# A change to a kernel

A Trainium2 kernel in Tile. Each change is traced through the code before it is run; then its result is given, and at the end why.

## The reference

~~~python
import jax, jax.numpy as jnp
from jax import lax
import numpy as np
D_MODEL = 1024
BATCH = 1
SEQ = 256
DEPTH = 1
DEC_BATCH = 1
DEC_SEQ = 1024
PAST_LEN = 128
HEAD_DIM = 64
A_HEADS = 8
A_KV_HEADS = 2
A_WINDOW = 128
B_GROUPS = ((128, 1), (512, 4), (2048, 16))
B_HEADS_PER_GROUP = 4
B_HEADS = B_HEADS_PER_GROUP * len(B_GROUPS)
N_BIAS_HEADS = A_HEADS + B_HEADS
REL_BUCKETS = 32
REL_MAX_DISTANCE = 1024
D_FF = 4 * D_MODEL
A_Q = A_HEADS * HEAD_DIM
A_KV = A_KV_HEADS * HEAD_DIM
B_W = B_HEADS * HEAD_DIM
B_OUT = B_HEADS_PER_GROUP * HEAD_DIM
IN_COLS = A_Q + 2 * A_KV + 3 * B_W + 2 * D_MODEL
RMS_EPS = 1e-6
NEG_INF = -1e30
kernel_name = 'hybrid_gated_window_dilated_encoder'
def _rmsnorm(x, g):
    x32 = x.astype(jnp.float32)
    y = x32 * lax.rsqrt(jnp.mean(x32 * x32, axis=-1, keepdims=True) + RMS_EPS)
    return (y * g.astype(jnp.float32)).astype(x.dtype)
def _rel_bucket(rel):
    half = REL_BUCKETS // 2
    max_exact = half // 2
    n = np.abs(rel)
    large = max_exact + (np.log(np.maximum(n, 1) / max_exact)
                         / np.log(REL_MAX_DISTANCE / max_exact) * (half - max_exact)).astype(np.int32)
    large = np.minimum(large, half - 1)
    return (np.where(rel > 0, half, 0) + np.where(n < max_exact, n, large)).astype(np.int32)
def _banded_attention(q, k, v, n, dist_scale, bias_table, sink):
    b, L, H, dh = q.shape
    G = k.shape[2]
    r = H // G
    nb = -(-L // n)
    Lp = nb * n
    qb = jnp.pad(q, ((0, 0), (0, Lp - L), (0, 0), (0, 0))).reshape(b, nb, n, G, r, dh)
    kv_pad = ((0, 0), (n, Lp - L + n), (0, 0), (0, 0))
    kp = jnp.pad(k, kv_pad).reshape(b, nb + 2, n, G, dh)
    vp = jnp.pad(v, kv_pad).reshape(b, nb + 2, n, G, dh)
    kb = jnp.concatenate([kp[:, :-2], kp[:, 1:-1], kp[:, 2:]], axis=2)
    vb = jnp.concatenate([vp[:, :-2], vp[:, 1:-1], vp[:, 2:]], axis=2)
    s = jnp.einsum('bnqgrd,bnkgd->bngrqk', qb, kb).astype(jnp.float32) * (dh ** -0.5)
    rel = np.arange(3 * n)[None, :] - n - np.arange(n)[:, None]
    bias = bias_table.astype(jnp.float32)[_rel_bucket(rel * dist_scale)]
    bias = jnp.transpose(bias.reshape(n, 3 * n, G, r), (2, 3, 0, 1))
    kpos = np.arange(nb)[:, None] * n + np.arange(3 * n)[None, :] - n
    valid = (np.abs(rel) <= n)[None] & ((kpos >= 0) & (kpos < L))[:, None, :]
    logits = jnp.where(valid[None, :, None, None], s + bias, NEG_INF)
    m = jnp.max(logits, axis=-1)
    if sink is not None:
        sink_r = sink.astype(jnp.float32).reshape(G, r)[..., None]
        m = jnp.maximum(m, sink_r)
    p = jnp.exp(logits - m[..., None])
    denom = jnp.sum(p, axis=-1)
    if sink is not None:
        denom = denom + jnp.exp(sink_r - m)
    o = jnp.einsum('bngrqk,bnkgd->bnqgrd', p.astype(vb.dtype), vb).astype(jnp.float32)
    o = o / jnp.transpose(denom, (0, 1, 4, 2, 3))[..., None]
    o = o.reshape(b, Lp, H, dh)[:, :L].astype(q.dtype)
    lse = jnp.transpose(m + jnp.log(denom), (0, 1, 4, 2, 3)).reshape(b, Lp, H)[:, :L]
    return o, lse
def _to_residues(t, dil):
    b, S = t.shape[:2]
    t = jnp.moveaxis(t.reshape((b, S // dil, dil) + t.shape[2:]), 2, 1)
    return t.reshape((b * dil, S // dil) + t.shape[3:])
def _from_residues(t, dil):
    bd, L = t.shape[:2]
    t = jnp.moveaxis(t.reshape((bd // dil, dil, L) + t.shape[2:]), 1, 2)
    return t.reshape((bd // dil, L * dil) + t.shape[3:])
def _dilated_mixture(q, k, v, bias_b):
    b, S, _, dh = q.shape
    outs, lses = [], []
    for gi, (window, dil) in enumerate(B_GROUPS):
        hs = slice(gi * B_HEADS_PER_GROUP, (gi + 1) * B_HEADS_PER_GROUP)
        o, lse = _banded_attention(_to_residues(q[:, :, hs], dil), _to_residues(k[:, :, hs], dil),
                                   _to_residues(v[:, :, hs], dil), window // (2 * dil), dil,
                                   bias_b[:, hs], None)
        outs.append(_from_residues(o, dil))
        lses.append(_from_residues(lse, dil))
    alpha = jax.nn.softmax(jnp.stack(lses), axis=0)
    o = jnp.sum(alpha[..., None] * jnp.stack(outs).astype(jnp.float32), axis=0)
    return o.astype(q.dtype).reshape(b, S, B_OUT)
def _layer(x, rel_bias, g_mix, w_in, b_gate, w_branch_a, w_branch_b, w_out, sink, g_mlp, w_up, w_down):
    b, S, _ = x.shape
    h = _rmsnorm(x, g_mix)
    z = h @ w_in
    o1 = A_Q
    o2 = o1 + A_KV
    o3 = o2 + A_KV
    o4 = o3 + B_W
    o5 = o4 + B_W
    o6 = o5 + B_W
    qa = z[..., :o1].reshape(b, S, A_HEADS, HEAD_DIM)
    ka = z[..., o1:o2].reshape(b, S, A_KV_HEADS, HEAD_DIM)
    va = z[..., o2:o3].reshape(b, S, A_KV_HEADS, HEAD_DIM)
    qb = z[..., o3:o4].reshape(b, S, B_HEADS, HEAD_DIM)
    kb = z[..., o4:o5].reshape(b, S, B_HEADS, HEAD_DIM)
    vb = z[..., o5:o6].reshape(b, S, B_HEADS, HEAD_DIM)
    gates = jax.nn.sigmoid((z[..., o6:] + b_gate).astype(jnp.float32)).astype(x.dtype)
    gates = gates.reshape(b, S, 2, D_MODEL)
    o_a, _ = _banded_attention(qa, ka, va, A_WINDOW, 1, rel_bias[:, :A_HEADS], sink)
    o_b = _dilated_mixture(qb, kb, vb, rel_bias[:, A_HEADS:])
    merged = gates[:, :, 0] * (o_a.reshape(b, S, A_Q) @ w_branch_a) + gates[:, :, 1] * (o_b @ w_branch_b)
    x = x + merged @ w_out
    h = _rmsnorm(x, g_mlp)
    return x + jnp.square(jax.nn.relu(h @ w_up)) @ w_down
def _encoder(x, rel_bias, g_mix, w_in, b_gate, w_branch_a, w_branch_b, w_out, attn_sink, g_mlp, w_up, w_down, g_final):
    for l in range(DEPTH):
        x = _layer(x, rel_bias, g_mix[l], w_in[l], b_gate[l], w_branch_a[l], w_branch_b[l], w_out[l],
                   attn_sink[l], g_mlp[l], w_up[l], w_down[l])
    return _rmsnorm(x, g_final)
def setup_inputs(seed: int = 0) -> dict:
    key = jax.random.key(seed)
    ks = jax.random.split(key, 14)
    def nrm(k, shape, scale):
        return scale * jax.random.normal(k, shape, jnp.float32)
    return {
        'x_prompt': nrm(ks[0], (BATCH, SEQ, D_MODEL), 1.0),
        'x_sample': nrm(ks[1], (DEC_BATCH, DEC_SEQ, D_MODEL), 1.0),
        'rel_bias': nrm(ks[2], (REL_BUCKETS, N_BIAS_HEADS), 0.5),
        'g_mix': 1.0 + nrm(ks[3], (DEPTH, D_MODEL), 0.05),
        'w_in': nrm(ks[4], (DEPTH, D_MODEL, IN_COLS), D_MODEL ** -0.5),
        'b_gate': nrm(ks[5], (DEPTH, 2 * D_MODEL), 0.1),
        'w_branch_a': nrm(ks[6], (DEPTH, A_Q, D_MODEL), A_Q ** -0.5),
        'w_branch_b': nrm(ks[7], (DEPTH, B_OUT, D_MODEL), B_OUT ** -0.5),
        'w_out': nrm(ks[8], (DEPTH, D_MODEL, D_MODEL), D_MODEL ** -0.5),
        'attn_sink': nrm(ks[9], (DEPTH, A_HEADS), 0.5),
        'g_mlp': 1.0 + nrm(ks[10], (DEPTH, D_MODEL), 0.05),
        'w_up': nrm(ks[11], (DEPTH, D_MODEL, D_FF), D_MODEL ** -0.5),
        'w_down': nrm(ks[12], (DEPTH, D_FF, D_MODEL), D_FF ** -0.5),
        'g_final': 1.0 + nrm(ks[13], (D_MODEL,), 0.05),
    }
def reference(x_prompt, x_sample, rel_bias, g_mix, w_in, b_gate, w_branch_a, w_branch_b, w_out,
              attn_sink, g_mlp, w_up, w_down, g_final):
    y_prompt = _encoder(x_prompt, rel_bias, g_mix, w_in, b_gate, w_branch_a, w_branch_b, w_out,
                        attn_sink, g_mlp, w_up, w_down, g_final)
    y_sample = _encoder(x_sample, rel_bias, g_mix, w_in, b_gate, w_branch_a, w_branch_b, w_out,
                        attn_sink, g_mlp, w_up, w_down, g_final)
    return (y_prompt, y_sample)
_drawn_inputs = setup_inputs
def setup_inputs(seed=0):
    import zlib
    import numpy as np
    out = dict(_drawn_inputs(seed))
    spreads = {}
    factors = {'g_mix': 6.058, 'b_gate': 8.0, 'attn_sink': 8.0, 'g_mlp': 4.64}
    for name, (base, spread) in spreads.items():
        noise = np.random.default_rng([zlib.crc32(name.encode()), seed]).standard_normal(out[name].shape)
        drawn = base * np.exp(spread * noise) if base else spread * noise
        out[name] = __import__('jax').numpy.asarray(drawn.astype(out[name].dtype))
    for name, factor in factors.items():
        out[name] = (out[name] * factor).astype(out[name].dtype)
    return out
~~~

## The kernel

This version passes the check below. Parts that the changes do not touch are left out, as marked.

~~~python
from contextlib import ExitStack
import numpy as np
import concourse.bass as bass
import concourse.tile as tile
from concourse import mybir
from concourse._compat import with_exitstack
from concourse.masks import make_identity
F32 = mybir.dt.float32
F32R = mybir.dt.float32r
AF = mybir.ActivationFunctionType
ALU = mybir.AluOpType
P = 128
D = 1024
KC = D // P
# ... lines 15 to 21 left out
FF = 4 * D
# ... lines 23 to 29 left out
assert ROOT * ROOT * D == 1.0
# ... lines 31 to 79 left out
):
# ... lines 81 to 98 left out
    def slot(name, shape=(P, D), dt=F32):
        return slots.tile(list(shape), dt, name=name, tag="m", bufs=N_M)
    def wslot(name, shape=(P, D), dt=F32):
# ... lines 102 to 131 left out
        def at(self, k, t0, n, nk=1):
# ... lines 133 to 170 left out
    def prepare(shared=False):
        i = len(ready)
        while len(raws) <= i:
# ... lines 174 to 190 left out
    def weight(ahead=None):
        i = taken[0]
        taken[0] += 1
        while len(ready) < min(len(specs), i + 1 + (AHEAD if ahead is None else ahead)):
# ... lines 195 to 224 left out
    scr_x = [dram.tile([P, D], F32, name=f"scr_x{t}") for t in range(NT)]
# ... lines 226 to 279 left out
    def each(part, sub):
        hi, lo = part
# ... lines 282 to 288 left out
    def prompt(part, tag="pv", mid=None):
        ps = bank(tag)
        lefts = [(hp[k // 4][0][:, k % 4, :], hp[k // 4][1][:, k % 4, :]) for k in range(KC)]
        six(ps[:, :NP], lefts, each(part, None), True, True, mid)
        return ps
    def right_pair(cols, out, make=wslot, vector=False, step=KC):
# ... lines 295 to 302 left out
        def part(src, shape):
# ... lines 304 to 306 left out
        if vector:
            yield from part(raw[0], (P, KC, P))
# ... lines 309 to 313 left out
        if not vector:
            yield
            yield from part(raw[0], (P, KC, P))
        for src, shape in ((ta, (P, 2, 4, P)), (tb, (P, 2, 4, P)), (raw[1], (P, KC, P))):
            yield from part(src, shape)
# ... lines 319 to 391 left out
    def attention_b(make):
# ... lines 393 to 462 left out
        def part(s, x, h, W):
            return s[:, 0, P * x + HD * h : P * x + HD * h + HD] if W == HD else s[:, h, P * x : P * x + W]
        def biased(u):
            at = logits[u - u % 2]
            s = live[u] = make("s", (P, 2, 2 * P), n=3)
            for tile, x in spots(u):
# ... lines 469 to 472 left out
                for h in range(2):
                    nc.vector.tensor_tensor_reduce(part(s, x, h, W), at(u, x, h), b[:, h, :], 1.0, -3.0e38,
                                                   op0=ALU.add, op1=ALU.max, accum_out=m[:, h : h + 1])
                nc.vector.tensor_scalar(nm_b[:, places(tile)], m, -1.0, None, op0=ALU.mult)
        def exponentials(u):
            s = live[u]
            for tile, x in spots(u):
                W = tile[3][1]
                nm, l = nm_b[:, places(tile)], l_b[:, places(tile)]
                for h in range(2):
                    nc.scalar.activation(part(s, x, h, W), part(s, x, h, W), AF.Exp,
# ... lines 484 to 581 left out
    with ExitStack() as pre:
# ... lines 583 to 621 left out
        def load_hot(i):
            hots.append(slot("hot")[: BUCKETS + 1, :])
            n = min(D, NL - D * i)
            nc.sync.dma_start(hots[i][:, :n], hot[:, D * i : D * i + n])
# ... lines 626 to 633 left out
        def square(t):
# ... lines 635 to 638 left out
            nc.scalar.activation(sds[t], ss, AF.Sqrt, bias=eps, scale=1.0 / D)
# ... lines 640 to 801 left out
    if True:
# ... lines 803 to 810 left out
        def flush(all_=False):
            while stores and (all_ or stores[0][0] + 1 < ticks[0]):
# ... lines 813 to 968 left out
    if True:
# ... lines 970 to 980 left out
        def blocks_of(u, t):
            W = tiles[t][1]
# ... lines 983 to 1060 left out
        def merge():
# ... lines 1062 to 1083 left out
            for g in range(3):
                for b, sl in ((0, slice(0, 32)), (2, slice(32, 40))):
                    R = place(g, b)[3]
# ... lines 1087 to 1091 left out
            for g in (1, 2):
                for b, sl in ((0, slice(0, 32)), (2, slice(32, 40))):
                    R = place(g, b)[3]
# ... lines 1095 to 1119 left out
            def load(k):
# ... lines 1121 to 1123 left out
                R = place(g, 2 if b == 2 else 0)[3]
# ... lines 1125 to 1138 left out
            def ahead(k):
                nonlocal nxt
                while nxt < len(items) and (nxt <= k or sum(cost[k : nxt + 1]) <= 3):
# ... lines 1142 to 1148 left out
            for k, (one, i, g) in enumerate(items):
                ahead(k)
                for b in (0, 1) if one is None else (one,):
                    t0, n = (BLOCKS[b][0], 512) if b < 2 else (0, NP)
                    R = place(g, b)[3]
                    r, c = held[k] if one is None else (held[k][:, 0, :], held[k][:, 1, :])
                    if b not in merged:
                        merged[b] = slot("merged", (P, 2, n))
                    m = merged[b][:, i, :]
                    if not g:
                        nc.gpsimd.tensor_tensor(m, r, c, op=ALU.mult)
                    else:
                        q = slice(t0 // R, (t0 + n) // R) if one is None else slice(0, n // R)
                        part = c.rearrange("p (q r) -> p q r", r=R)[:, q]
                        nc.gpsimd.tensor_tensor(part, r.rearrange("p (r q) -> p q r", r=R)[:, q], part, op=ALU.mult)
                        c = c[:, t0 : t0 + n] if one is None else c
                        nc.gpsimd.tensor_tensor(m, m, c, op=ALU.add)
                    yield
                del held[k]
    mT = Wide("mT", KC, F32, ())
    def split_m(t, hh, out):
        n = 2 if hh else KC
        mhi = [qslot("mhi", (P, n, P), F32R) if hh else slot("mhi", (P, n, P), F32R) for _ in range(KC // n)]
        mlo = slot("mlo", (P, KC, P), F32R)
        for c in range(0, KC, 2):
            split(mhi[c // n][:, c % n : c % n + 2, :], mlo[:, c : c + 2, :], mT.at(c, P * t, P, 2))
            yield
        out += [(mhi[k // n][:, k % n, :], mlo[:, k, :]) for k in range(KC)]
    first_m, second_m, x2 = [], [], []
    def load_x2(t):
        x2.append(slot(f"x2_{t}"))
        nc.sync.dma_start(x2[t], x_rows(t))
    early_m = split_m(0, 0, first_m)
    if True:
        ob_hi, ob_lo = Wide("obhi", 2, F32R, ()), Wide("oblo", 2, F32R, ())
        o_hi, o_lo = Wide("ohi", 4, F32R, ()), Wide("olo", 4, F32R, ())
        banks_t = {}
        def high_b(b):
            ob_hi.block(b)
            ob_lo.block(b)
            nc.scalar.activation(ob_hi.t[b, 0], merged[b], AF.Copy)
        def low_b(b):
            nc.vector.tensor_tensor(ob_lo.t[b, 0], merged[b], ob_hi.t[b, 0].bitcast(F32), op=ALU.subtract)
        rows_o = {}
        def load_o(t):
            if t % 2 == 0:
                rows_o[t] = slot("o", (P, 4, 2, P))
                nc.sync.dma_start(rows_o[t], scr_o[t // 2])
        def turn_a(t):
            if t in (0, 4, 8):
                o_hi.block(t // 4)
                o_lo.block(t // 4)
            o = rows_o[t - t % 2][:, :, t % 2, :]
            nc.vector.tensor_tensor(o, o, wide_l[t // 2][:, :, P * (t % 2) : P * (t % 2) + P], op=ALU.mult)
            per = o_hi.per(P * t)
            parts = [(o_hi.at(k, P * t, P, per), o_lo.at(k, P * t, P, per), o[:, k : k + per, :])
                     for k in range(0, 4, per)]
            banks_t["a", t] = parts
            for hi, _, src in parts:
                nc.scalar.activation(hi, src, AF.Copy)
        def low_a(t):
            for hi, lo, src in banks_t.pop(("a", t)):
                nc.vector.tensor_tensor(lo, src, hi.bitcast(F32), op=ALU.subtract)
        def sums_a():
            sinks = nsink.unsqueeze(2).to_broadcast([P, AH, NT])
            nc.vector.tensor_tensor(nm_a, nm_a, sinks, op=ALU.subtract)
            nc.scalar.activation(nm_a, nm_a, AF.Exp)
            nc.vector.tensor_tensor(l_a, l_a, nm_a, op=ALU.add)
            nc.vector.reciprocal(l_a, l_a)
        def rows_a():
            ps, n = bank("mm", "tn"), AH * NT
            nc.tensor.transpose(ps[:n, :P], l_a.rearrange("p h t -> p (h t)"), ident)
            rows = qslot("o", (P, 2, P))[:n, 0, :]
            nc.vector.tensor_copy(rows, ps[:n, :P])
            a = scr_l1[:, :]
            nc.gpsimd.dma_start(bass.AP(a.tensor, a.offset, [[P, n], [1, P]]), rows)
        wide_l = {}
        def widen(t):
            r = wide_l[t // 2] = slot("wl", (P, 4, 2 * P))
            a = scr_l1[:, :]
            for h in range(2):
                nc.gpsimd.dma_start(r[HALVES[h]], bass.AP(a.tensor, a.offset + T * h + P * t, [[0, HD], [2 * T, 4], [1, 2 * P]]))
# ... lines 1231 to 1237 stand in the diff
            low_w()
            w_as[i] = weight(0)
        def load_gate(i):
# ... lines 1241 to 1250 stand in the diff
                c = jobs[i][2] + KC * (jobs[i][0] == "b")
                nc.scalar.activation(sgs[i], sgs[i], AF.Sigmoid, bias=bg[:, c : c + 1])
        load_h21()
        load_prompt(0, unit0[0])
        units[0] = unit0
        order = [(u, t) for u in range(4) for t in range(NT)]
        n = len(order)
        fill = logits()
        bias_1 = load_bias(1, lambda name, shape: a3(name, shape, 2))
        merges = merge()
        next(merges)
        steps_of(fill, 2)
        for j in range(0, n + 4, 2):
            if j == n:
                for i in range(8, 15):
                    load_gate(i)
            if j % 4 == 2 and 5 < j < n:
                values_of((order[j - 6], order[j - 4]))
            if j < n:
                scores(*order[j])
            if j % 4 == 0 and j:
                transposes(*order[j - 4])
            if j < n:
                next(fill)
                exponentials(*order[j])
                scores(*order[j + 1])
            else:
                steps_of(fill, 2 if j == n else 0)
                if j == n:
                    sums_a()
            if j % 4 == 0 and j:
                transposes(*order[j - 2])
            if j < n:
                if j in (n - 4, n - 2):
                    low_w() if j == n - 4 else low_b(0)
                next(fill, None)
                if j > 2:
                    steps_of(merges, 1 + j // 2 % 2)
                exponentials(*order[j + 1])
            if j == n - 4:
                high_b(0)
            if j < n and order[j][1] == 0 and order[j][0] < 3:
                u = order[j][0] + 1
                units[u] = load_unit(u), bias_1 if u == 1 else load_bias(u, lambda name, shape: a3(name, shape, 2))
            if j in (n - 8, n - 6):
                fetch()
            if j in (n - 6, n - 2):
                high_w()
            if j == n:
                low_w()
                w_bs = [weight(0), weight(0)]
                fetch()
                steps_of(merges, 2)
                for i in range(2):
                    open_gate(i)
            if j == n + 2:
                rows_a()
                widen(0)
                widen(2)
            if j in (n - 4, n - 2):
                for i in range(4):
                    load_gate(2 * (j - n + 4) + i)
            if j in (n - 4, n - 2):
                load_o(j - n + 4)
        run(merges)
        w_as = [None] * 4
        run(fill)
        side = {1: [(values_of, (order[n - 4], order[n - 2]))], 2: [(high_b, 1)], 3: [(low_b, 1)],
                8: [(turn_a, 0), (high_a, 0)], 9: [(turn_a, 1)], 10: [(weigh, 0), (high_b, 2)], 11: [(low_a, 0), (low_b, 2)],
                13: [(low_a, 1)], 15: [(turn_a, 2)], 17: [(turn_a, 3)], 18: [(high_a, 1)], 19: [(low_a, 2)],
                20: [(low_a, 3)], 22: [(weigh, 1), (turn_a, 8)], 24: [(turn_a, 9), (turn_a, 4)],
                25: [(low_a, 8), (turn_a, 5)], 26: [(low_a, 9), (turn_a, 6)], 27: [(low_a, 4), (turn_a, 7)],
                28: [(low_a, 5), (low_a, 6)], 29: [(low_a, 7)], 33: [(high_a, 2), (weigh, 2)], 35: [(high_a, 3), (weigh, 3)]}
        side_loads = {8: [(widen, 8)], 10: [(load_o, 8)], 14: [(widen, 4)], 16: [(load_o, 4)],
# ... lines 1325 to 1332 stand in the diff
                fetch()
            if i > 41:
                load_x2(i - 42)
            open_gate(i + 2)
            for f, t in side.get(i, ()):
                f(t)
            if i in (38, 40, 42, 46):
                prepare()
            hi, lo = w_bs[c // 4] if x == "b" else w_as[c // 2]
            per, src = (4, (ob_hi, ob_lo)) if x == "b" else (2, (o_hi, o_lo))
            cols = slice(P * (c % per), P * (c % per) + P)
            ps = bank("mm")
            run(mm3(ps[:, :n], [((hi[:, k, cols], lo[:, k, cols]), tuple(y.at(k, t0, n) for y in src))
                                for k in range(2 if x == "b" else 4)]))
            if (b, 0) not in mT.t:
                mT.block(b)
            m, sg = mT.at(c, t0, n), sgs.pop(i)
            if x == "b":
                nc.vector.tensor_tensor(m, ps[:, :n], sg, op=ALU.mult)
            else:
                nc.vector.tensor_tensor(sg, ps[:, :n], sg, op=ALU.mult)
                nc.vector.tensor_tensor(m, m, sg, op=ALU.add)
            if i > len(jobs) - 6:
                next(early_m, None)
        run(split_m(1, 0, second_m))
        last.close()
    att_pool.close()
    for t in range(len(x2), NT):
        load_x2(t)
    hp_raw = {}
    raws_h = {}
    def turn_prompt(t, tags=("pt", "pt")):
        if not hp_raw:
            for i in range(2):
                hp_raw[i] = slot("praw", (P, 4, NP))
        cols = slice(P * (t - 8), P * (t - 7))
        banks = turned(t, tags)
        yield
        for h in range(2):
            nc.scalar.activation(hp_raw[h][:, :, cols], banks[h], AF.Copy)
    def split_prompt():
        for h in range(2):
            hp[h] = slot("phi", (P, 4, NP), F32R), slot("plo", (P, 4, NP), F32R)
            split(*hp[h], hp_raw.pop(h))
    def turn_sample(t):
        half, cols = t // 4, slice(P * (t % 4), P * (t % 4) + P)
        if t % 4 == 0:
            for k in range(2):
                raws_h[half, k] = [slot("hraw", (P, 2, 512)) for _ in range(2)]
        banks = turned(t)
        yield
        for h in range(2):
            for i in range(2):
                nc.scalar.activation(raws_h[half, h][i][:, :, cols], banks[h][:, 2 * i : 2 * i + 2, :], AF.Copy)
    def combine():
        a11, a12, a21, a22 = raws_h[0, 0], raws_h[0, 1], raws_h[1, 0], raws_h[1, 1]
        s1 = [slot("s1", (P, 2, 512)) for _ in range(2)]
        s2 = [slot("s2", (P, 2, 512)) for _ in range(2)]
        combined.update({S1: s1, S2: s2, S3: a21, A22: a22, S4: a12})
        for q in (slice(0, 3 * P), slice(3 * P, 4 * P)):
            for i in range(2):
                nc.vector.tensor_tensor(s1[i][:, :, q], a21[i][:, :, q], a22[i][:, :, q], op=ALU.add)
                yield
                nc.vector.tensor_tensor(s2[i][:, :, q], s1[i][:, :, q], a11[i][:, :, q], op=ALU.subtract)
                yield
            for i in range(2):
                nc.vector.tensor_tensor(a21[i][:, :, q], a11[i][:, :, q], a21[i][:, :, q], op=ALU.subtract)
                yield
    combined = {}
    def combine_last():
        s2, a12 = combined[S2], combined[S4]
        for i in range(2):
            nc.vector.tensor_tensor(a12[i], a12[i], s2[i], op=ALU.subtract)
        for i in range(2):
            act[S4][i] = slot("chi", (P, 2, 512), F32R), slot("clo", (P, 2, 512), F32R)
            split(*act[S4][i], a12[i])
    def right_up(j, out, make=wslot):
        return right_pair([w_up3[:, :, c : c + P] for c in (2 * P * j, 2 * P * j + P)], out, make, j == 1)
    with ExitStack() as pre:
        late = pre.enter_context(tc.tile_pool(name="late", bufs=4))
        def lslot(name, shape=(P, D), dt=F32):
# ... lines 1414 to 1426 left out
        for hh in range(2):
# ... lines 1428 to 1432 left out
            def part(t):
# ... lines 1434 to 1436 left out
            if hh:
                part(0)
            else:
                parts[0] = first_m
            if hh:
                part(1)
            else:
                parts[1] = second_m
            for t in range(NT):
# ... lines 1446 to 1449 left out
                if hh == 0:
                    nc.vector.tensor_tensor(x2[t][:, sl], x2[t][:, sl], ps, op=ALU.add)
                    part(t + 2)
# ... lines 1453 to 1460 left out
                xn[t] = slot("xn", (P, D))
# ... lines 1462 to 1464 left out
                nc.scalar.activation(sd, ss, AF.Sqrt, bias=eps, scale=1.0 / D)
# ... lines 1466 to 1473 left out
                part(t + 2)
# ... lines 1475 to 1688 left out
    with ExitStack() as pre:
# ... lines 1690 to 1708 left out
        def store_u():
            while stores_u:
# ... lines 1711 to 1797 left out
_OUTS = [((1, NP, D), "float32"), ((1, NS, D), "float32")]
# ... lines 1799 to 1814 left out
~~~

## The check

Each version is built for the chip and then run in the instruction-level simulator with its race detector on. The run must end, and the outputs must be finite and agree with the reference within bounds. A version can fail by a data race, a semaphore race, a deadlock, NaN or inf, wrong values, a read of memory that it has not written, or a refusal by the build. The simulator fills memory that was never written with NaN and refuses most reads of bytes that still belong to an earlier tile. Tile gives a tile its slot at its first write; tiles of one tag take their slots in the order in which the code first writes them, while other ready work may be reordered; a deadlock over slots is found when the kernel is built. The race detector takes semaphore waits and drains, with what follows from them, as order. Queue order serves between TensorE's matmuls and transposes, except in the row-tile case below; on another engine it does not order a compute instruction's write after an earlier compute instruction's read, whatever the distance. It also counts as data races, when nothing orders them, two engines on one PSUM bank and 32-partition quadrant, reads included; two matmuls from different row tiles of one tiling mode into one bank and quadrant; and two Pool instructions in which different Q7 cores both read or both write the same 16 partitions, the cores being counted from each operand's start partition. A wait on an engine's compute instruction covers its earlier compute instructions. Most reads of SBUF or PSUM bytes last written under another tensor's name are refused, padding included.

## Change 1, to the kernel above

~~~diff
--- before.py
+++ after.py
@@ -1231,7 +1231,7 @@
         jobs = [(x, b, c) for x, b in (("b", 0), ("b", 1), ("b", 2), ("a", 0), ("a", 2), ("a", 1))
                 for c in range(KC if x == "b" else 4)]
         jobs += [("a", b, c) for b in range(3) for c in range(4, KC)]
-        sgs = {}
+        sgs, gates, requested = {}, [None], [15]
         def high_a(i):
             high_w()
         def weigh(i):
@@ -1241,10 +1241,10 @@
             if i < len(jobs):
                 x, b, c = jobs[i]
                 t0, n = BLOCKS[b]
-                if c % 2 == 0:
-                    z = slot("sg", (P, 2, 512))
-                sgs[i] = z[:, c % 2, :n] if c % 2 == 0 else sgs[i - 1, 0][:, 1, :n]
-                sgs[i, 0] = z if c % 2 == 0 else None
+                x = c % (D // n)
+                if not x:
+                    gates[0] = slot("sg", (P, D // n, n))
+                sgs[i] = gates[0][:, x, :]
                 nc.sync.dma_start(sgs[i], scr_g[c + KC * (x == "b")][:, t0 : t0 + n])
         def open_gate(i):
             if i < len(jobs):
@@ -1325,8 +1325,9 @@
                       20: [(widen, 6)], 22: [(load_o, 6)]}
         for i, (x, b, c) in enumerate(jobs):
             t0, n = BLOCKS[b]
-            if i > 6:
-                load_gate(i + 8)
+            while i > 6 and requested[0] <= i + (10 if 9 < i < 24 else 8):
+                load_gate(requested[0])
+                requested[0] += 1
             for f, t in side_loads.get(i, ()):
                 f(t)
             if i in (8, 24, 26, 31, 34, 38, 42):
~~~

### Trace

1. The diff, hunk by hunk.
 - Hunk 1: `sgs, gates, requested = {}, [None], [15]` adds two one-element lists, the current gate tile and the next job index to load.
 - Hunk 2, `load_gate`: the local `x` becomes `c % (D // n)`. The tile becomes `slot("sg", (P, D // n, n))`, tag "m", taken when `x` is 0. `sgs[i]` becomes `gates[0][:, x, :]`. The DMA line with `scr_g[c + KC * (x == "b")]` is an unchanged context line.
 - Hunk 3: one `load_gate(i + 8)` per trip becomes a `while` up to `i + 10` for `9 < i < 24`, otherwise up to `i + 8`.

2. Job numbering. `jobs` gives b block 0 at 0..7, b block 1 at 8..15, b block 2 at 16..23. Then come a block 0, c 0..3, at 24..27, a block 2 at 28..31 and a block 1 at 32..35. The last run, c 4..7, is a0 at 36..39, a1 at 40..43, a2 at 44..47. Total 48. The width n is 512 for blocks 0 and 1, and 256 for block 2 (`(0, NP)` in `merge`, and SEQ is 256).

3. Tile shape. For n = 512, `D // n` is 2 and the tile is (P, 2, 512), 4096 bytes per partition. For n = 256 it is (P, 4, 256), also 4096 bytes. `slot` shares one tag, and the default (P, D) fp32 tile is 4096 bytes too, so the tag's size does not grow.

4. Does every run of jobs begin where `x` is 0, so that `gates[0]` is the right tile? Runs start at c = 0 or c = 4. For modulus 2 and for modulus 4 both give 0. Within a run c climbs by one, so jobs 16..19 share a tile, 20..23 share one, 28..31 share one and 44..47 share one. Job 15 (c = 7, modulus 2) takes place 1 of the tile made by job 14, whose load is the last of `range(8, 15)` at `j == n`. No place is used twice and none is out of bounds.

5. Is any job skipped or loaded twice by the counter? Jobs 0..7 are loaded at `j` in (n-4, n-2), jobs 8..14 at `j == n`. At i = 7 the limit is 15 and `requested[0]` is 15: one load. At i = 9 the limit is 17. At i = 10 the limit is 20: jobs 18, 19, 20. At i = 23 the limit is 33. At i = 24 and 25 the limits 32 and 33 load nothing; at i = 26 job 34 loads. At i = 40 the limit is 48, and `if i < len(jobs)` makes that call empty. Each job is loaded once, always before `open_gate(i + 2)` reads it.

6. Could the earlier requests hold more "m" slots and close a cycle over slots? Count live gate tiles at trip i. Old code at i = 10 holds jobs 10..18: 5 tiles. New holds 10..20: tiles 10, 12, 14, 16 and 20: 5. At i = 19 old holds 19..27: 5; new holds 19..29: tiles 16, 20, 24, 26, 28: 5. At i = 22 old holds 22..30: 5; new holds 22..32: tiles 20, 24, 26, 28, 32: 5. At i = 23 new still has 5. At i = 31 both have 5. In the trips between, the new code has 4 or 5. So the demand for slots does not rise at the counted peaks, although the order of first writes against `widen` and `load_o` shifts. N_M is in a left-out line, so an exact occupancy cannot be formed; nothing printed shows a cycle.

7. Are the engines and orders legal? The DMA still goes from DRAM to SBUF on `nc.sync`, with a contiguous row of n elements. The Sigmoid activation and the multiplication touch only `sgs[i]`, disjoint places of a tile. Tile places the waits between the DMA, ScalarE and VectorE, and a slot is released after all its accessors. No PSUM access changes.

8. What does the DMA line read? `x, b, c = jobs[i]` binds `x` to "a" or "b"; then `x = c % (D // n)` rebinds it to an integer. A later use is `scr_g[c + KC * (x == "b")]`. An integer compared with "b" is False, so the index is `c` for every job.
 - Job 0, ("b", 0, 0): old index 0 + 8 = 8, new index 0.
 - Job 13, ("b", 1, 5): old 13, new 5.
 - Job 23, ("b", 2, 7): old 15, new 7.
 - Job 24, ("a", 0, 0): old 0, new 0, unchanged.

9. Does something make rows 0..7 right for the b jobs? `open_gate` adds `bg[:, c : c + 1]` with `c = jobs[i][2] + KC * (jobs[i][0] == "b")`, so gate columns 8..15 belong to branch b, as in the reference, where `gates[:, :, 1]` multiplies `o_b @ w_branch_b`. The bias therefore still comes from branch b while the pre-activation comes from branch a. The job loop then does `tensor_tensor(m, ps[:, :n], sg, op=ALU.mult)` for `x == "b"` with its own `x`, which is untouched. The product uses sigmoid(z_a + b_b) in place of sigmoid(z_b + b_b).

10. Is the data at least finite and written? Rows 0..7 of `scr_g` are what the a jobs read in both versions. The lines that write them are left out; they are projection outputs of the same shape, so a finite value is expected, and the sigmoid bounds it. The two halves of z come from independent columns of `w_in`, and with `g_mix` scaled by 6.058 the pre-activations have a spread of about 6. Gates are mostly near 0 or 1, so swapping z_a for z_b flips many of them. All 24 b jobs are affected, in both outputs; the error is of the size of the branch itself.

11. Weighing. Tile indexing, the request counter, slot demand and order close. A slot deadlock remains only a remote possibility, because the count of live gate tiles does not grow. The rebinding of `x` is certain on every schedule and leaves finite, badly wrong gates for branch b. The forecast is wrong values.

Verdict before the run: it gives wrong values (chance of passing: 2 in 100).

### Result

The version gave wrong values.

~~~text
output 0 (1, 256, 1024): relative error 7.009e-01 (under 2e-2 is asked for); farthest at (0, 226, 65): -1.7486793994903564 for 2.432828903198242
output 1 (1, 1024, 1024): relative error 7.018e-01 (under 2e-2 is asked for); farthest at (0, 234, 811): 3.7100133895874023 for 0.04568503797054291
~~~

## Trying a fix

Step 8 already found the fault: `x` rebound to an integer makes `KC * (x == "b")` zero in `load_gate`. The relative errors, 7.009e-01 in output 0 and 7.018e-01 in output 1, fit all 24 b jobs taking branch a's gates. The place index needs its own name, leaving `x` the branch.

~~~diff
--- before.py
+++ after.py
@@ -1242,8 +1242,8 @@
                 x, b, c = jobs[i]
                 t0, n = BLOCKS[b]
-                x = c % (D // n)
-                if not x:
+                at = c % (D // n)
+                if not at:
                     gates[0] = slot("sg", (P, D // n, n))
-                sgs[i] = gates[0][:, x, :]
+                sgs[i] = gates[0][:, at, :]
                 nc.sync.dma_start(sgs[i], scr_g[c + KC * (x == "b")][:, t0 : t0 + n])
         def open_gate(i):
~~~

With `at` holding the place, `x` stays "a" or "b", so the DMA reads `scr_g` row `c + KC` for a b job, matching the bias column in `open_gate`. The four-place tiles and the earlier requests stay. No instruction or tile is added over the failing version, which built and ran to a comparison of values, so slots and races should be unchanged. A second, smaller value error hidden behind the large one is the remaining risk. Chance of passing: 95 in 100.

The patched version passed the check.

The pass confirms the renaming: both outputs now agree with the reference, and the change's tiles and earlier requests build together without a deadlock; the patched version was not run on a chip. The patch cures the fault, adds no order and gives up nothing of the change. "branch a's gates" says too much: only the gate inputs were branch a's, while `open_gate` still added branch b's bias.

## Why change 1 failed

The deciding rule is Python's, and the code shows it: an assignment changes what every later use of that name in the function reads, and an integer never equals `"b"`. Before the change these lines were safe because they tested `c % 2` without naming it, so the branch letter reached the DMA line. A chip would be harmed too: the wrong DRAM row is an address fixed in the program.

The trace in hindsight. The verdict was right. Step 8 decided it, and step 9 closed the escape: nothing later restores branch b's rows. Steps 6 and 10 rested on left-out lines, for `N_M` and for the writers of `scr_g`. The results settle both doubts: the failing run ended with finite values, and the patched version keeps the same counter, tile shapes and request order, so they close no cycle over slots in the build.

To carry over. When a change reuses a local name for a new value, read every later use of that name in the function, unchanged context lines included; a comparison such as `x == "b"` turns false without any error.
